# A change to a kernel

A Trainium2 kernel in raw Bass. Each change is traced through the code before it is run; then its result is given, and at the end why.

## The inputs

From the reference program:

~~~python
D_MODEL = 1024
BATCH = 1
SEQ = 512
DEPTH = 1
CTX_LEN = 256
GRID_W = 64
CONV_DIM = D_MODEL
CONV_K = 31
SSM_EXPAND = 2
SSM_INNER = SSM_EXPAND * D_MODEL
SSM_HEAD_DIM = 64
SSM_HEADS = SSM_INNER // SSM_HEAD_DIM
SSM_GROUPS = 8
SSM_HPG = SSM_HEADS // SSM_GROUPS
SSM_STATE = 128
SSM_CONV_K = 5
SSM_CHUNK = 128
SSM_GN = SSM_GROUPS * SSM_STATE
XBC_DIM = SSM_INNER + 2 * SSM_GN
D_FF = 4 * D_MODEL
N_BRANCH = 2
COL_XBC = 0
COL_DT = COL_XBC + XBC_DIM
COL_Z = COL_DT + 2 * SSM_HEADS
COL_GLU = COL_Z + SSM_INNER
COL_GATE = COL_GLU + 2 * CONV_DIM
PROJ_DIM = COL_GATE + N_BRANCH * D_MODEL
EPS = 1e-6
F32 = jnp.float32
_first_inputs = first_inputs
_narrow_inputs = first_inputs
HEAD_DIM = 64
RWKV_HEADS = 8
RWKV_WIDTH = RWKV_HEADS * HEAD_DIM
ATT_Q_HEADS = 8
ATT_KV_HEADS = 2
ATT_GROUP = ATT_Q_HEADS // ATT_KV_HEADS
ATT_WIDTH = ATT_Q_HEADS * HEAD_DIM
KV_WIDTH = ATT_KV_HEADS * HEAD_DIM
WINDOW = 128
BLOCK = 128
DECAY_LORA = 32
ICLR_LORA = 32
GATE_LORA = 96
def setup_inputs(seed=0):
    out = dict(first_inputs(seed))
    for name, value in second_inputs(seed + 1).items():
        if name != "x":
            out[name + "_2"] = value
    for name, value in third_inputs(seed + 2).items():
        if name != "x":
            out[name + "_3"] = value
    return out
def setup_inputs(seed=0):
    import zlib
    import numpy as np
    out = dict(_drawn_inputs(seed))
    spreads = {}
    factors = {'ssm_d': 8.0,
     'gm_ln_g_3': 25.981,
     'gm_ln_b_3': 28.152,
     'gm_b_s_3': 26.518,
     'fox_b_f_3': 48.616,
     'final_norm_g_3': 21.494,
     'ffn_norm_g_3': 3.256,
     'fox_w_o_3': 13.679,
     'ffn_conv_b_3': 3.16,
     'fox_w_qkvf_3': 4.993}
    for name, (base, spread) in spreads.items():
        noise = np.random.default_rng([zlib.crc32(name.encode()), seed]).standard_normal(out[name].shape)
        drawn = base * np.exp(spread * noise) if base else spread * noise
        out[name] = __import__('jax').numpy.asarray(drawn.astype(out[name].dtype))
    for name, factor in factors.items():
        out[name] = (out[name] * factor).astype(out[name].dtype)
    return out
~~~

## The kernel

This version passes the check below. Parts that the changes do not touch are left out, as marked.

~~~python
import math
from contextlib import ExitStack, contextmanager
# ... lines 3 to 8 stand in the diff
P = 128
D = 1024
DB = D // P
T = 512
TC = 256
EPS = 1e-6
RING = 4
SLOT = 2048
class Order:
    def __init__(self, eng, sem):
        self.eng, self.sem, self.n = eng, sem, 0
        self.at = None
# ... lines 21 to 24 left out
    def wait(self, mark):
        if self.at is None:
            self.eng.wait_ge(self.sem, mark)
        else:
            i, base, per = self.at
            self.eng.wait_ge(self.sem, i * per + mark)
    def then(self, ins):
        self.wait(self.tick(ins))
    @contextmanager
    def loop(self, iters, per):
        base = self.n
        with self.eng.Fori(0, iters) as i:
            self.at = (i, base, per)
            yield i
            assert self.n - base == per, (self.n - base, per)
        self.at = None
        self.n = base + per * iters
# ... lines 42 to 49 stand in the diff
        self.sems.append(self.nc.alloc_semaphore(f"{self.name}_{name}"))
        return self.sems[-1]
    def close(self):
        self.nc.clear_and_free_semaphores(self.sems)
        self.nc.all_engine_barrier()
        self.ctx.close()
class Job:
    def __init__(self, w, rhs, kb, cols, parts=1, by="act", m=P, ready=None, tokens=False):
        self.tokens = tokens
        self.ready = ready
        self.w, self.rhs, self.kb, self.cols, self.parts, self.by, self.m = w, rhs, kb, cols, parts, by, m
        self.steps = w.shape[1] // cols * parts
        self.nb = 1 if tokens else max(1, cols // P)
        self.units = self.nb * len(rhs)
        assert kb * cols <= SLOT and kb * P * parts == w.shape[0] and RING % parts == 0
        self.full, self.rest = divmod(self.steps, RING)
    def blocks(self, s):
        return s // self.parts * self.units
class Stream:
    def __init__(self, st, jobs, act_banks, dve_banks):
        self.st, self.jobs = st, jobs
        self.ring = [st.sb(f"weights{s}", [P, SLOT]) for s in range(RING)]
        self.landed = [st.sem(f"weights_landed{s}") for s in range(RING)]
        self.products = st.sem("products_done")
        self.banks = {"act": act_banks, "dve": dve_banks}
        self.emptied = {"act": st.sem("banks_emptied_by_scalar"), "dve": st.sem("banks_emptied_by_vector")}
        step = unit = 0
        done = {"act": 0, "dve": 0}
# ... lines 78 to 84 left out
    def _fill(self, sp, j, s, i, free_at):
        if free_at is not None:
            sp.wait_ge(self.products, free_at)
        group = i * (RING // j.parts) + s // j.parts
        part = s % j.parts
        src = j.w.rearrange("(k p) n -> p k n", p=P)[:, part * j.kb:(part + 1) * j.kb, bass.ds(group * j.cols, j.cols)]
        slot = (j.step0 + s) % RING
        dst = self.ring[slot][:, 0:j.kb * j.cols].rearrange("p (k n) -> p k n", k=j.kb)
        sp.dma_start(dst, src).then_inc(self.landed[slot], 16)
# ... lines 94 to 97 left out
    def load(self, sp, j):
        self.load_first(sp, j)
        self.load_rest(sp, j)
# ... lines 101 to 108 left out
    def _step(self, pe, j, s, i):
        g = j.step0 + s
        slot = g % RING
        pe.wait_ge(self.landed[slot], i * 16 + (g // RING + 1) * 16)
        w = self.ring[slot][:, 0:j.kb * j.cols].rearrange("p (k n) -> p k n", k=j.kb)
        part = s % j.parts
        banks, emptied = self.banks[j.by], self.emptied[j.by]
# ... lines 116 to 132 left out
    def multiply(self, pe, j):
        assert j.full <= 1 or j.blocks(RING) % len(self.banks[j.by]) == 0
        if j.full > 1:
            with pe.Fori(0, j.full) as i:
                for s in range(RING):
                    self._step(pe, j, s, i)
        elif j.full:
            for s in range(RING):
                self._step(pe, j, s, 0)
        for s in range(j.rest):
            self._step_rest(pe, j, s)
    def _step_rest(self, pe, j, s):
        self._step(pe, j, s, j.full)
    def open_banks(self, eng, by):
        eng.sem_inc(self.emptied[by], len(self.banks[by]))
    def _empty(self, eng, j, s, i, take):
        if s % j.parts != j.parts - 1:
            return
        for b in range(j.nb):
            for q in range(len(j.rhs)):
                u = j.blocks(s) + b * len(j.rhs) + q
                banks = self.banks[j.by]
                eng.wait_ge(self.products, i * (RING * j.units) + (j.unit0 + s * j.units + b * len(j.rhs) + q + 1))
                bank = banks[(j.block0 + u) % len(banks)][0:j.m, 0:j.cols if j.tokens else j.rhs[q](0).shape[-1]]
                n = i * (RING // j.parts * j.nb) + (s // j.parts * j.nb + b)
                take(bank, n, q, i, u).then_inc(self.emptied[j.by], 1)
    def empty(self, eng, j, take, order=None, per=0):
        if j.full > 1:
            with (order.loop(j.full, per) if order and per else eng.Fori(0, j.full)) as i:
                for s in range(RING):
                    self._empty(eng, j, s, i, take)
        elif j.full:
            for s in range(RING):
                self._empty(eng, j, s, 0, take)
        for s in range(j.rest):
            self._empty(eng, j, s, j.full, take)
    def wait_emptied(self, eng, j, n=None, extra=0):
        total = j.steps // j.parts * j.units
        k = (total if n is None else n)
        eng.wait_ge(self.emptied[j.by], k + (len(self.banks[j.by]) + j.block0))
class Norm:
    def __init__(self, st, core, name, src, n, bank, work):
        self.core, self.src, self.n, self.bank = core, src, n, bank
        self.squares_buf, self.rms, self.rstd = work
        self.squared, self.summed, self.rooted = (st.sem(f"{name}_{what}") for what in ("squared", "summed", "rooted"))
    @staticmethod
    def work(st):
        return [st.sb(f"squares{k}", [P, T]) for k in range(2)], st.sb("rms", [P, T]), st.sb("rstd", [P, T])
    def squares(self, act, wait):
        for k in range(self.n):
# ... lines 183 to 185 left out
            act.activation(self.squares_buf[k % 2][:], self.src(k), ACT.Square).then_inc(self.squared, 1)
# ... lines 187 to 189 left out
            pe.matmul(self.bank[:, :], self.core.mean_of_width[:], self.squares_buf[k % 2][:],
                      start=k == 0, stop=k == self.n - 1).then_inc(self.summed, 1)
    def root(self, act, eps):
        act.wait_ge(self.summed, self.n)
        act.activation(self.rms[:], self.bank[:, :], ACT.Sqrt, scale=DB / self.n, bias=eps).then_inc(self.rooted, 1)
# ... lines 195 to 200 stand in the diff
    def add(self, name, *pieces):
        n = pieces[0][1].shape[0]
        self.first[name] = self.rows
        for col, ap in pieces:
            done = 0
            while done < n:
                row = self.rows + done
                k = min(n - done, P - row % P)
                self.loads.append((row // P, row % P, k, col, ap[done:done + k, :]))
                done += k
# ... lines 211 to 216 left out
class Core:
    pass
def allocate_core(nc, ctx, ins):
    core = Core()
    core.nc, core.ins = nc, ins
    sb = lambda name, shape: ctx.enter_context(nc.sbuf_tensor(name, shape, F32))
    core.ident = sb("ident", [P, P])
    core.mean_of_width = sb("mean_of_width", [P, P])
    core.mean_of_head = sb("mean_of_head", [P, P])
    core.eps = sb("eps", [P, 1])
    core.resid = sb("resid", [P, DB, T])
# ... lines 228 to 255 left out
    core.columns = sb("columns", [P, par.tiles * P])
    core.mod = sb("mod", [P, 6 * DB, 2])
    core.cond = sb("cond", [P, DB, 2])
    return core
def column(core, name, k=0, n=1):
    first = core.par.first[name]
    if isinstance(k, int):
        return core.columns[:, first + k:first + k + n]
    return core.columns[:, bass.ds(k + first, n)]
def setup_stage(core, x, ctx_in, normed, tok):
    nc, par, ins = core.nc, core.par, core.ins
    st = Stage(nc, "setup")
    raw = st.sb("raw_params", [P, par.tiles, P])
# ... lines 269 to 274 left out
    banks = st.banks(8)
    zeroed, constants, params_in = st.sem("zeroed"), st.sem("constants"), st.sem("params_in")
    tok_in = [st.sem(f"tokens_in{k}") for k in range(2)]
    v_order, a_order = st.sem("vector_order"), st.sem("scalar_order")
# ... lines 279 to 282 left out
    stream = Stream(st, [ada], banks[0:2], banks[2:3])
# ... lines 284 to 288 left out
        def _(sp):
            stream.load_first(sp, ada)
            sp.dma_start(tok[:, 0:4, :], x.rearrange("(b p) d -> p b d", p=P)).then_inc(tok_in[0], 16)
            sp.dma_start(tok[:, 4:6, :], ctx_in.rearrange("(b p) d -> p b d", p=P)).then_inc(tok_in[1], 16)
            stream.load_rest(sp, ada)
# ... lines 294 to 355 left out
            def keep(bank, n, q, i, u):
                return act.activation(core.mod[:, bass.ds(n, 1), :] if not isinstance(n, int) else core.mod[:, n, :],
                                      bank, ACT.Copy)
# ... lines 359 to 391 left out
BB = SSM_GROUPS
# ... lines 393 to 397 left out
COL_GATE = COL_GLU + 2 * D
CONV_K, SHORT_K = 31, 5
SEG = 64
NSEG = T // SEG
PAD, SPAD = CONV_K // 2, SHORT_K // 2
def at(buf, n):
    return buf[:, n:n + 1, :] if isinstance(n, int) else buf[:, bass.ds(n, 1), :]
def projection_stage(core, normed, u, u_dram, xs, bc, bc_dram, cxb, cxb_dram, dt, dta):
    nc, w_in = core.nc, core.ins["w_in"][0]
    st = Stage(nc, "proj")
# ... lines 408 to 416 left out
    RAW = 2
# ... lines 418 to 422 left out
    banks = st.banks(8)
    latents = lambda k: normed[:, k, 0:T]
    context = lambda k: normed[:, k, T:T + TC]
    def steps(w, rhs, by="act"):
        return [Job(w[:, c:c + 256], rhs, DB, 256, by=by) for c in range(0, w.shape[1], 256)]
# ... lines 428 to 436 left out
    stream = Stream(st, [*mixed(glu_b), *mixed(glu_a[s] for s in GLU_ORDER), xj, *mixed(bj), dtj, *mixed(cj)], banks[0:4], banks[4:6])
    padded, conv_done = st.sem("padded"), st.sem("long_conv_order")
    v_conv_done = st.sem("long_conv_of_vector")
    raw_free_l, raw_free_c = st.sem("raw_latents_free"), st.sem("raw_context_free")
    v_order, a_order = st.sem("vector_order"), st.sem("scalar_order")
# ... lines 442 to 464 left out
        def _(pe):
            for j in stream.jobs:
                stream.multiply(pe, j)
# ... lines 468 to 500 left out
                def take(bank, n, q, i, s):
                    act.wait_ge((raw_free_l, raw_free_c)[q], n + (first + 1))
                    raw = (raw_l, raw_c)[q][s // pieces % RAW]
                    return act.activation(raw[:, SPAD:SPAD + bank.shape[-1]], bank, ACT.Copy)
# ... lines 505 to 602 left out
def ssd_stage(core, cum_dram, xs, bc_dram, cxb_dram, dt, dta, normed, ssm_gate):
    nc, w_in = core.nc, core.ins["w_in"][0]
    st = Stage(nc, "ssd")
    H, G, R, N = SSM_HEADS, SSM_GROUPS, SSM_HPG, SSM_N
    W = R * SSM_P
    GB = W // P
    sb = st.sb
# ... lines 610 to 629 left out
    w_z, w_gate = sb("w_z", [P, DB, W]), sb("w_gate", [P, DB, P])
# ... lines 631 to 634 left out
    ones, after, before = mix[:, 4, 0, :], mix[:, 4, 1, :], mix[:, 4, 2, :]
    dta_tm = mix[:, 5, 0:3, :].rearrange("p c (x h) -> p (c x) h", h=2 * H)
    cum_t = mix[0:H, 0:2, :, :].rearrange("h d c t -> h d (c t)")
    banks = st.banks(8)
# ... lines 639 to 655 left out
    v_order, p_order = st.sem("vector_order"), st.sem("pool_order")
# ... lines 657 to 919 left out
def merge_stage(core, normed, ssm_gate, u_dram, y):
    nc, ins = core.nc, core.ins
    st = Stage(nc, "merge")
    resid, mod = core.resid, core.mod
    hidden = st.sb("mlp_hidden", [P, 4 * DB, T])
    conv_gate, merged, u = (hidden[:, k * DB:(k + 1) * DB, :] for k in range(3))
    normed = normed[:, :, 0:T]
    mean = st.sb("mean", [P, T])
    scale2 = st.sb("scale2", [P, DB])
    work = Norm.work(st)
    banks = st.banks(8)
# ... lines 931 to 935 left out
    h_scaled, h_ready, finished = st.sem("h_scaled"), st.sem("h_ready"), st.sem("finished")
    v_order = st.sem("vector_order")
    w_in = ins["w_in"][0]
    def after(sem, per=1):
        return lambda eng, k: eng.wait_ge(sem, (k + 1) * per)
    gate = [Job(w_in[:, c:c + D // 2], [lambda k: normed[:, k, :]], DB, 256, by="act") for c in (COL_GATE, COL_GATE + D // 2)]
# ... lines 942 to 946 left out
    stream = Stream(st, [*gate, conv_out, ssm_out, out, mlp1, mlp2], banks[0:4], banks[4:6])
# ... lines 948 to 951 left out
    with nc.Block() as block:
        @block.sync
        def _(sp):
            sp.dma_start(u, u_dram).then_inc(u_in, 16)
            for j in stream.jobs:
                stream.load(sp, j)
# ... lines 958 to 997 left out
        def _(dve):
# ... lines 999 to 1011 left out
            for k in range(DB):
                dve.scalar_tensor_tensor(u[:, k, :], u[:, k, :], column(core, "conv_ln_w", k), work[2][:], ALU.mult, ALU.mult).then_inc(u_scaled, 1)
            stream.wait_emptied(dve, gate[1])
# ... lines 1015 to 1030 left out
            for k in range(DB):
                dve.scalar_tensor_tensor(normed[:, k, :], resid[:, k, :], scale2[:, k:k + 1], work[2][:], ALU.mult, ALU.mult).then_inc(h_scaled, 1)
# ... lines 1033 to 1039 left out
            for k in range(DB):
                dve.scalar_tensor_tensor(resid[:, k, :], resid[:, k, :], column(core, "final_norm_w", k), work[2][:], ALU.mult, ALU.mult).then_inc(finished, 1)
    st.close()
def first_block(core, scratch):
    nc, ins = core.nc, core.ins
    with ExitStack() as ctx:
        sb = lambda name, shape, stack=ctx: stack.enter_context(nc.sbuf_tensor(name, shape, F32))
        xs, normed, ssm_gate = sb("ssm_x", [P, XB, T]), sb("normed_tokens", [P, DB, T + TC]), sb("ssm_gate", [P, DB, T])
        with ExitStack() as inner:
            dt, dta = (sb(f"ssm_{n}", [2 * SSM_HEADS, T + TC], inner) for n in ("dt", "dt_a"))
            with ExitStack() as proj:
# ... lines 1051 to 1053 left out
                setup_stage(core, ins["x"][0], ins["ctx"][0], normed, tokens)
# ... lines 1055 to 1058 left out
F2B = F2 // P
# ... lines 1060 to 1066 left out
COL_ATT = COL_XG + LORA_G
KVW = 128
COL_GATE2 = COL_ATT + RW + 2 * KVW
GN_EPS = 64e-5
QH, KVH, NEG = 8, 2, -1e30
# ... lines 1072 to 1126 stand in the diff
                for k in range(DB):
                    dve.scalar_tensor_tensor(resid[:, k, :], resid[:, k, :], column(core, final_w, k), work[2][:], ALU.mult, ALU.mult).then_inc(finished, 1)
    st.close()
def each(sem, base=0):
    return lambda eng, k: eng.wait_ge(sem, base + k + 1)
def mix_stage(core, shifted, lora, att, gates_dram, r7, masks):
    nc, ins = core.nc, core.ins
    st = Stage(nc, "mix")
    resid, w_in = core.resid, ins["w_in_2"][0]
    normed = st.sb("normed", [P, DB, T])
    work = Norm.work(st)
# ... lines 1138 to 1143 left out
    banks = st.banks(8)
    small = banks[5:8]
    normed_ready, v_order, a_order, p_order = (st.sem(n) for n in ("normed_ready", "vector_order", "scalar_order", "pool_order"))
# ... lines 1147 to 1152 left out
    ready = lambda pe, k: pe.wait_ge(normed_ready, k + 1)
# ... lines 1154 to 1158 left out
    gate = Job(w_in[:, COL_GATE2:COL_GATE2 + 2 * D], rhs, DB, 256, by="act")
    stream = Stream(st, narrow + [rkv, attj, gate], banks[0:4], [])
    norm = Norm(st, core, "norm", lambda k: resid[:, k, :], DB, banks[4], work)
# ... lines 1162 to 1166 left out
    with nc.Block() as block:
        @block.sync
        def _(sp):
            for w, n in zip(lora_w, ("rwkv_w_lora_up_2", "rwkv_a_lora_up_2", "rwkv_g_lora_up_2")):
                sp.dma_start(w[:], ins[n][0]).then_inc(lora_in, 16)
            for j in stream.jobs:
                stream.load(sp, j)
# ... lines 1174 to 1222 left out
        def _(act):
# ... lines 1224 to 1236 left out
            for q, out, bias in ((0, lw, "rwkv_w0_2"), (1, a, "rwkv_a0_2"), (2, g, None)):
                for b in range(RWB):
                    act.wait_ge(small_done, q * RWB + b + 1)
                    src = small_bank(q * RWB + b)[:, :]
# ... lines 1241 to 1327 left out
    same, full = [place[:, 0, n * P:(n + 1) * P] for n in range(2)], place[:, 0, 2 * P:3 * P]
# ... lines 1329 to 1334 left out
    order.then(pool.affine_select(out=window[:, :, P:2 * P], in_=window[:, :, P:2 * P], compare_op=ALU.is_ge, fill=NEG,
                                  base=0, pattern=[[0, CH], [-1, P]], channel_multiplier=1))
    order.then(pool.affine_select(out=full, in_=full, compare_op=ALU.is_ge, fill=0.0, base=0, pattern=[[1, P]], channel_multiplier=-1))
# ... lines 1338 to 1344 left out
        now, before = same[(n + 1) % 2], same[n % 2]
        order.then(pool.memset(now, 1.0))
        grid = now.rearrange("p (b t) -> p b t", t=m)
        order.then(pool.affine_select(out=grid, in_=grid, compare_op=ALU.is_ge, fill=0.0, base=0, pattern=[[-m, P // m], [0, m]], channel_multiplier=1))
        order.then(pool.affine_select(out=grid, in_=grid, compare_op=ALU.is_ge, fill=0.0, base=m - 1, pattern=[[m, P // m], [0, m]], channel_multiplier=-1))
# ... lines 1350 to 1355 left out
    nc, ins = core.nc, core.ins
    st = Stage(nc, "branch")
    sb = st.sb
# ... lines 1359 to 1385 left out
    banks = st.banks(8)
    w1_bank, t_bank, spare = banks[0:2], banks[2:4], banks[4]
    score_bank, pt_bank, o_bank = banks[5], banks[6], banks[7]
    sem = st.sem
    v_order, p_order = sem("vector_order"), sem("pool_order")
# ... lines 1391 to 1412 left out
        def _(sp):
            sp.dma_start(sinks[:], ins["attn_sinks_2"].to_broadcast([P, QH])).then_inc(sinks_in, 16)
# ... lines 1415 to 1491 left out
                def fill(n):
                    if 4 <= n < 7:
                        pe.wait_ge(token_major, i * 3 + (n - 3))
                    elif n >= 7:
                        pe.wait_ge(masked, i * NP + (n - 6))
                    return fill_bank(n)
# ... lines 1498 to 1695 left out
    nc, ins = core.nc, core.ins
    st = Stage(nc, "join")
    resid = core.resid
# ... lines 1699 to 1702 left out
    banks = st.banks(8)
    gn_bank = banks[6:8]
    gates_in, v_order, made = st.sem("gates_in"), st.sem("vector_order"), st.sem("eps_made")
# ... lines 1706 to 1710 left out
    stream = Stream(st, [attn, rwkv, out], banks[0:4], banks[4:6])
    with nc.Block() as block:
        @block.sync
        def _(sp):
            stream.load(sp, attn)
            sp.dma_start(gates[:], gates_dram).then_inc(gates_in, 16)
            for j in stream.jobs[1:]:
                stream.load(sp, j)
        @block.gpsimd
        def _(pool):
            pool.memset(eps[:], GN_EPS).then_inc(made, 1)
# ... lines 1722 to 1737 left out
        def _(act):
            for b in range(RWB):
                act.wait_ge(centered, b + 1)
                act.activation(sq[:, b, :], y[:, b, :], ACT.Square).then_inc(squared, 1)
            act.wait_ge(made, 1)
            for b in range(RWB):
                act.wait_ge(var, b + 1)
                act.activation(sq[:, b, :], gn_bank[b % 2][:, :], ACT.Sqrt, bias=eps[:]).then_inc(rooted, 1)
            stream.open_banks(act, "act")
            stream.empty(act, attn, lambda bank, n, q, i, s: act.activation(merged[:, n, :], bank, ACT.Copy))
# ... lines 1748 to 1772 left out
def second_block(core, gates_dram):
    nc, ins = core.nc, core.ins
    swiglu_stage(core, "swiglu1", "ffn1_norm_2", ins["ffn1_w_gate_2"][0], ins["ffn1_w_up_2"][0], ins["ffn1_w_down_2"][0])
    with ExitStack() as ctx:
        sb = lambda name, shape: ctx.enter_context(nc.sbuf_tensor(name, shape, F32))
        y, y_att = sb("log_decay_then_y", [P, RWB, T]), sb("exp_minus_then_attention", [P, RWB, T])
        bonus, g = sb("rwkv_bonus", [P, RWB, T]), sb("rwkv_gate", [P, RWB, T])
        with ExitStack() as inner:
# ... lines 1781 to 1788 left out
            with nc.sbuf_tensor("lora", [P, 3, T + 1], F32) as lora:
# ... lines 1790 to 1798 left out
FB3 = F3 // P
FH = 16
NEG3 = -1e30
def normed_residual(dve, order, norm, core, normed, weight, ready, first=0):
    norm.inverse(dve, order)
    for k in range(DB):
        dve.scalar_tensor_tensor(normed[:, k, :], core.resid[:, k, :], column(core, weight, first + k), norm.rstd[:],
                                 ALU.mult, ALU.mult).then_inc(ready, 1)
def gating_stage(core):
    nc, ins = core.nc, core.ins
    st = Stage(nc, "gating")
    sb, sem = st.sb, st.sem
    resid = core.resid
    normed = sb("normed", [P, DB, T])
# ... lines 1813 to 1818 left out
    STEPS = E3 // 256
    part = sb("partial_sums", [P, CH, STEPS])
    mean, var, rstd, eps = sb("mean", [P, CH]), sb("variance", [P, CH]), sb("v_rstd", [P, CH]), sb("ln_eps", [P, 1])
    work = Norm.work(st)
    banks = st.banks(8)
    normed_ready, v_order, a_order = sem("normed_ready"), sem("vector_order"), sem("scalar_order")
# ... lines 1825 to 1832 left out
    stream = Stream(st, [vj, uj, out], banks[0:4], banks[4:6])
    norm = Norm(st, core, "norm", lambda k: resid[:, k, :], DB, banks[6], work)
    s_banks = banks[6:8]
    with nc.Block() as block:
        @block.sync
        def _(sp):
            sp.dma_start(w_s[:], ins["gm_w_s_3"][0].rearrange("g t s -> t g s")).then_inc(w_in_sem, 16)
            stream.load(sp, vj)
            sp.dma_start(ln_g[:], ins["gm_ln_g_3"].to_broadcast([P, E3])).then_inc(small_in, 16)
            sp.dma_start(ln_b[:], ins["gm_ln_b_3"].to_broadcast([P, E3])).then_inc(small_in, 16)
            sp.dma_start(b_s[:].rearrange("p g t -> p (g t)"), ins["gm_b_s_3"].rearrange("l g t -> l (g t)").to_broadcast([P, GROUPS3 * P])).then_inc(small_in, 16)
            stream.load(sp, uj)
            stream.load(sp, out)
        @block.gpsimd
        def _(pool):
            pool.memset(eps[:], LN_EPS).then_inc(masked, 1)
            pool.wait_ge(w_in_sem, 16)
            pool.affine_select(out=w_s[:], in_=w_s[:], compare_op=ALU.is_ge, fill=0.0, base=0, pattern=[[0, GROUPS3], [-1, P]],
                               channel_multiplier=1).then_inc(masked, 1)
# ... lines 1852 to 1871 left out
        def _(act):
# ... lines 1873 to 1878 left out
            for half in range(2):
                act.wait_ge(w_turned, half + 1)
                act.activation(w_t[:, 4 * half:4 * half + 4, :], banks[7][:, :].rearrange("p (g t) -> p g t", g=4), ACT.Copy).then_inc(w_taken, 1)
# ... lines 1882 to 1885 left out
        def _(dve):
# ... lines 1887 to 1892 left out
            for c in range(CH):
                dve.tensor_scalar(v[:, c, :], v[:, c, :], mean[:, c:c + 1], None, ALU.subtract).then_inc(mean_ready, 1)
# ... lines 1895 to 1915 left out
                dve.tensor_tensor(u[:, n, :], u[:, n, :], s_sum, ALU.mult).then_inc(us_ready, 1)
            stream.empty(dve, out, lambda bank, n, q, i, s: dve.tensor_tensor(at(resid, n), bank.unsqueeze(1), at(resid, n), ALU.add))
    st.close()
def conv_ffn_stage(core, layer):
    nc, ins = core.nc, core.ins
# ... lines 1921 to 1991 stand in the diff
    st = Stage(nc, "fox")
    sb, sem = st.sb, st.sem
    resid, w = core.resid, ins["fox_w_qkvf_3"][0]
    DH = D // FH
    normed = sb("normed", [P, DB, T])
# ... lines 1997 to 2010 left out
    work = Norm.work(st)
    banks = st.banks(8)
    normed_ready, v_order, made = sem("normed_ready"), sem("vector_order"), sem("constants")
# ... lines 2014 to 2020 left out
    fj = Job(w[:, 3 * D:3 * D + FH], rhs, DB, FH, by="act", m=FH, ready=lambda pe, kb: pe.wait_ge(normed_ready, kb + 1))
# ... lines 2022 to 2024 left out
    out = Job(ins["fox_w_o_3"][0], [lambda kb: o_t[:, kb, :]], DB, 256, by="dve", ready=lambda pe, kb: pe.wait_ge(o_taken, kb + 1))
    stream = Stream(st, [fj, qj, kj, vj, out], banks[0:4], banks[4:6])
    norm = Norm(st, core, "norm", lambda kb: resid[:, kb, :], DB, banks[6], work)
# ... lines 2028 to 2033 left out
        def _(sp):
            for j in (fj, qj):
                stream.load(sp, j)
            sp.wait_ge(cum_ready, 1)
            sp.dma_start(cum_dram, cum[:]).then_inc(cum_out, 16)
            stream.load(sp, kj)
            sp.wait_ge(cum_out, 16)
            sp.dma_start(cum_k[:].rearrange("p h t -> p (h t)"), cum_dram.rearrange("(o h) t -> o (h t)", o=1).to_broadcast([P, FH * T])).then_inc(spread, 16)
            for j in (vj, out):
                stream.load(sp, j)
# ... lines 2044 to 2189 left out
    st = Stage(nc, "finish")
    resid = core.resid
    normed = st.sb("normed", [P, DB, T])
    out = st.sb("out", [P, CH, D])
    work = Norm.work(st)
    banks = st.banks(5)
    normed_ready, v_order, turned, taken, sent = (st.sem(n) for n in ("normed_ready", "vector_order", "turned", "taken", "sent"))
    norm = Norm(st, core, "norm", lambda k: resid[:, k, :], DB, banks[4], work)
    with nc.Block() as block:
        @block.sync
        def _(sp):
            for c in range(CH):
                sp.wait_ge(taken, 2 * (c + 1))
                sp.dma_start(result[c * P:(c + 1) * P, :], out[:, c, :]).then_inc(sent, 16)
            sp.wait_ge(sent, 16 * CH)
# ... lines 2205 to 2217 left out
        def _(act):
            norm.squares(act, lambda eng, k: None)
            norm.root(act, core.eps[:])
            for n in range(2 * CH):
                c, half = divmod(n, 2)
                act.wait_ge(turned, n + 1)
                act.activation(out[:, c, half * T:(half + 1) * T], banks[n % 4][:, :], ACT.Copy).then_inc(taken, 1)
        @block.vector
        def _(dve):
            order = Order(dve, v_order)
            normed_residual(dve, order, norm, core, normed, "final_norm_g_3", normed_ready)
# ... lines 2229 to 2242 left out
        core = allocate_core(nc, ctx, ins)
# ... lines 2244 to 2251 left out
    arrays, ins = {}, {}
# ... lines 2253 to 2255 left out
        ins[name] = nc.dram_tensor(f"in_{name}", array.shape, mybir.dt.from_np(array.dtype), kind="ExternalInput").ap()
# ... lines 2257 to 2260 left out
~~~

## The check

Each version is built for the chip and then run in the instruction-level simulator with its race detector on. The run must end, and the outputs must be finite and agree with the reference within bounds. A version can fail by a data race, a semaphore race, a deadlock, NaN or inf, wrong values, a read of memory that it has not written, or a refusal by the build. The simulator fills memory that was never written with NaN and refuses most reads of bytes that still belong to an earlier tile.

## Change 1, to the kernel above

~~~diff
--- before.py
+++ after.py
@@ -3,6 +3,7 @@
 import concourse.bass as bass
 from concourse import mybir
 F32 = mybir.dt.float32
+F32R = mybir.dt.float32r
 ALU = mybir.AluOpType
 ACT = mybir.ActivationFunctionType
 AX = mybir.AxisListType
@@ -42,8 +43,12 @@
 class Stage:
     def __init__(self, nc, name):
         self.nc, self.name, self.ctx, self.sems = nc, name, ExitStack(), []
-    def sb(self, name, shape):
-        return self.ctx.enter_context(self.nc.sbuf_tensor(f"{self.name}_{name}", shape, F32))
+    def sb(self, name, shape, dtype=F32):
+        return self.ctx.enter_context(self.nc.sbuf_tensor(f"{self.name}_{name}", shape, dtype))
+    def sb_twice(self, name, shape):
+        with self.nc.sbuf_tensor(f"{self.name}_{name}", shape, F32) as whole:
+            pass
+        return whole, self.sb(f"{name}_low", shape, F32R)
     def banks(self, n):
         return [self.ctx.enter_context(self.nc.psum_tensor(f"{self.name}_bank{k}", [P, 512], F32)) for k in range(n)]
     def sem(self, name):
@@ -195,6 +200,128 @@
     def inverse(self, dve, order):
         dve.wait_ge(self.rooted, 1)
         order.then(dve.reciprocal(self.rstd[:], self.rms[:]))
+class SplitStream:
+    STEP, AHEAD = 2, 2
+    def __init__(self, st, jobs, act_banks, dve_banks):
+        self.jobs = jobs
+        self.ring, self.low = zip(*(st.sb_twice(f"weights{s}", [P, SLOT]) for s in range(RING)))
+        self.high = [st.sb(f"weights_high{s}", [P, SLOT], F32R) for s in range(self.AHEAD)]
+        self.landed = [st.sem(f"weights_landed{s}") for s in range(RING)]
+        self.products, self.high_done, self.low_done = st.sem("products_done"), st.sem("weights_high"), st.sem("weights_low")
+        self.banks = {"act": act_banks, "dve": dve_banks}
+        self.emptied = {"act": st.sem("banks_emptied_by_scalar"), "dve": st.sem("banks_emptied_by_vector")}
+        self.total, done = 0, {"act": 0, "dve": 0}
+        for j in jobs:
+            j.step0, j.block0 = self.total, done[j.by]
+            self.total += j.steps
+            done[j.by] += j.steps // j.parts * j.units
+            assert self.STEP % j.units == 0 and len(j.rhs) == 1
+    def steps(self, eng, j, body, order=None, per=0):
+        full = j.full - (j is self.jobs[-1])
+        if full > 1:
+            with (order.loop(full, per) if order and per else eng.Fori(0, full)) as i:
+                for s in range(RING):
+                    body(i, s)
+        for n in range(0 if full == 1 else full * RING, j.steps):
+            body(n // RING, n % RING)
+    def _step(self, j, i, s, ahead=0):
+        g = j.step0 + s + ahead
+        if isinstance(i, int) and i * RING + g >= self.total:
+            return None
+        return g
+    def _width(self, j, i, g):
+        if isinstance(i, int):
+            j = [job for job in self.jobs if job.step0 <= i * RING + g][-1]
+        else:
+            assert j is self.jobs[-1] or j.rest >= self.AHEAD or len({job.kb * job.cols for job in self.jobs}) == 1
+        return j.kb * j.cols
+    def load(self, sp):
+        for j in self.jobs:
+            def fill(i, s, j=j):
+                g = self._step(j, i, s)
+                if not isinstance(i, int) or i * RING + g >= RING:
+                    sp.wait_ge(self.products, i * (RING * self.STEP) + (g - RING + 1) * self.STEP)
+                group, part = i * (RING // j.parts) + s // j.parts, s % j.parts
+                src = j.w.rearrange("(k p) n -> p k n", p=P)[:, part * j.kb:(part + 1) * j.kb, bass.ds(group * j.cols, j.cols)]
+                dst = self.ring[g % RING][:, 0:j.kb * j.cols].rearrange("p (k n) -> p k n", k=j.kb)
+                sp.dma_start(dst, src).then_inc(self.landed[g % RING], 16)
+            if j is self.jobs[0]:
+                for s in range(RING):
+                    fill(0, s)
+                with sp.Fori(1, j.full) as i:
+                    for s in range(RING):
+                        fill(i, s)
+                for s in range(j.rest):
+                    fill(j.full, s)
+            else:
+                self.steps(sp, j, fill)
+    def split_high(self, act, j, i, s, ahead=None):
+        ahead = self.AHEAD if ahead is None else ahead
+        g = self._step(j, i, s, ahead)
+        if g is None:
+            return
+        act.wait_ge(self.landed[g % RING], i * 16 + (g // RING + 1) * 16)
+        if not isinstance(i, int) or i * RING + g >= self.AHEAD:
+            act.wait_ge(self.products, i * (RING * self.STEP) + (g - self.AHEAD + 1) * self.STEP)
+        n = self._width(j, i, g)
+        act.activation(self.high[g % self.AHEAD][:, 0:n], self.ring[g % RING][:, 0:n], ACT.Copy).then_inc(self.high_done, 1)
+    def split_low(self, dve, j, i, s, ahead=None):
+        ahead = self.AHEAD if ahead is None else ahead
+        g = self._step(j, i, s, ahead)
+        if g is None:
+            return
+        dve.wait_ge(self.high_done, i * RING + (g + 1))
+        n = self._width(j, i, g)
+        dve.tensor_tensor(self.low[g % RING][:, 0:n], self.ring[g % RING][:, 0:n], self.high[g % self.AHEAD][:, 0:n].bitcast(F32),
+                          ALU.subtract).then_inc(self.low_done, 1)
+    def multiply(self, pe, j):
+        def body(i, s):
+            g = self._step(j, i, s)
+            pe.wait_ge(self.low_done, i * RING + (g + 1))
+            parts = [b[:, 0:j.kb * j.cols].rearrange("p (k n) -> p k n", k=j.kb) for b in (self.high[g % self.AHEAD], self.low[g % RING])]
+            w_high, w_low = parts
+            part = s % j.parts
+            banks = self.banks[j.by]
+            for b in range(j.nb):
+                n = j.block0 + j.blocks(s) + b
+                if part == 0:
+                    pe.wait_ge(self.emptied[j.by], i * j.blocks(RING) + (n + 1))
+                out = banks[n % len(banks)]
+                for k in range(j.kb):
+                    if j.ready and isinstance(i, int) and i == 0 and s < j.parts and b == 0:
+                        j.ready(pe, part * j.kb + k)
+                    x_high, x_low = j.rhs[0](part * j.kb + k)
+                    first, last = part == 0 and k == 0, part == j.parts - 1 and k == j.kb - 1
+                    cols = slice(b * P, b * P + P)
+                    pe.matmul(out[:, :], w_high[:, k, cols], x_low, start=first, stop=False)
+                    pe.matmul(out[:, :], w_low[:, k, cols], x_high, start=False, stop=False)
+                    ins = pe.matmul(out[:, :], w_high[:, k, cols], x_high, start=False, stop=last)
+                ins.then_inc(self.products, self.STEP // j.units)
+        if j.ready:
+            for s in range(RING):
+                body(0, s)
+            full = j.full - (j is self.jobs[-1])
+            if full > 1:
+                with pe.Fori(1, full) as i:
+                    for s in range(RING):
+                        body(i, s)
+            for n in range(max(full, 1) * RING, j.steps):
+                body(n // RING, n % RING)
+        else:
+            self.steps(pe, j, body)
+    def open_banks(self, eng, by):
+        eng.sem_inc(self.emptied[by], len(self.banks[by]))
+    def empty(self, eng, j, i, s, take):
+        if s % j.parts != j.parts - 1:
+            return
+        for b in range(j.nb):
+            u = j.blocks(s) + b
+            eng.wait_ge(self.products, i * (RING * self.STEP) + ((j.step0 + s) * self.STEP + (b + 1) * self.STEP // j.units))
+            banks = self.banks[j.by]
+            n = i * (RING // j.parts * j.nb) + (s // j.parts * j.nb + b)
+            take(banks[(j.block0 + u) % len(banks)][:, :], n, i, u).then_inc(self.emptied[j.by], 1)
+    def wait_emptied(self, eng, j, n=None):
+        eng.wait_ge(self.emptied[j.by], (j.steps // j.parts * j.units if n is None else n) + (len(self.banks[j.by]) + j.block0))
 class Params:
     def __init__(self):
         self.rows, self.first, self.loads = 0, {}, []
@@ -1072,55 +1199,96 @@
 LEVELS = (2, 4, 8, 16, 32)
 NH = RW // HEAD
 GB2 = 2 * DB
+class SplitOperand:
+    def __init__(self, st, name, blocks):
+        self.whole, self.low = st.sb_twice(name, [P, blocks, T])
+        self.high = st.sb(f"{name}_high", [P, blocks, T], F32R)
+        self.high_done, self.low_done = st.sem(f"{name}_high"), st.sem(f"{name}_low")
+    def round(self, act, n):
+        act.activation(at(self.high, n), at(self.whole, n), ACT.Copy).then_inc(self.high_done, 1)
+    def rest(self, eng, n):
+        eng.wait_ge(self.high_done, n + 1)
+        eng.tensor_tensor(at(self.low, n), at(self.whole, n), at(self.high, n).bitcast(F32), ALU.subtract).then_inc(self.low_done, 1)
+    def parts(self, k):
+        return self.high[:, k, :], self.low[:, k, :]
+    def ready(self, pe, k):
+        pe.wait_ge(self.low_done, k + 1)
 def swiglu_stage(core, name, norm_w, w_gate, w_up, w_down, final_w=None):
     nc = core.nc
     st = Stage(nc, name)
     resid = core.resid
-    normed = st.sb("normed", [P, DB, T])
-    hidden = st.sb("hidden", [P, F2B, T])
+    normed, hidden = SplitOperand(st, "normed", DB), SplitOperand(st, "hidden", F2B)
     work = Norm.work(st)
     banks = st.banks(8)
-    normed_ready, finished, v_order = st.sem("normed_ready"), st.sem("finished"), st.sem("vector_order")
-    gate = Job(w_gate, [lambda k: normed[:, k, :]], DB, 256, by="act", ready=lambda pe, k: pe.wait_ge(normed_ready, k + 1))
-    up = Job(w_up, [lambda k: normed[:, k, :]], DB, 256, by="dve")
-    down = Job(w_down, [lambda k: hidden[:, k, :]], F2B // 2, P, parts=2, by="dve")
-    stream = Stream(st, [gate, up, down], banks[0:4], banks[4:6])
+    normed_whole, finished, v_order = st.sem("normed_whole"), st.sem("finished"), st.sem("vector_order")
+    gate = Job(w_gate, [normed.parts], DB, 256, by="act", ready=normed.ready)
+    up = Job(w_up, [normed.parts], DB, 256, by="dve")
+    down = Job(w_down, [hidden.parts], F2B // 2, P, parts=2, by="dve", ready=hidden.ready)
+    stream = SplitStream(st, [gate, up, down], banks[0:4], banks[4:6])
     norm = Norm(st, core, "norm", lambda k: resid[:, k, :], DB, banks[6], work)
     final = Norm(st, core, "final", lambda k: resid[:, k, :], DB, banks[6], work)
     with nc.Block() as block:
         @block.sync
         def _(sp):
-            for j in stream.jobs:
-                stream.load(sp, j)
+            stream.load(sp)
+        @block.gpsimd
+        def _(pool):
+            for k in range(DB):
+                normed.rest(pool, k)
         @block.tensor
         def _(pe):
             norm.sums(pe)
-            stream.multiply(pe, gate)
-            stream.multiply(pe, up)
-            stream.wait_emptied(pe, up)
-            stream.multiply(pe, down)
+            for j in stream.jobs:
+                stream.multiply(pe, j)
             if final_w:
                 final.sums(pe)
         @block.scalar
         def _(act):
             norm.squares(act, lambda eng, k: None)
+            stream.split_high(act, gate, 0, 0, ahead=0)
             norm.root(act, core.eps[:])
             stream.open_banks(act, "act")
-            stream.empty(act, gate, lambda bank, n, q, i, s: act.activation(at(hidden, n), bank.unsqueeze(1), ACT.Silu))
+            stream.split_high(act, gate, 0, 1, ahead=0)
+            for k in range(DB):
+                act.wait_ge(normed_whole, k + 1)
+                normed.round(act, k)
+            def gate_step(i, s):
+                stream.empty(act, gate, i, s, lambda bank, n, i, u: act.activation(at(hidden.whole, n), bank.unsqueeze(1), ACT.Silu))
+                stream.split_high(act, gate, i, s)
+            def up_step(i, s):
+                stream.split_high(act, up, i, s)
+                for b in range(up.nb):
+                    n = i * (RING * up.nb) + (s * up.nb + b)
+                    stream.wait_emptied(act, up, n + 1)
+                    hidden.round(act, n)
+            stream.steps(act, gate, gate_step)
+            stream.steps(act, up, up_step)
+            stream.steps(act, down, lambda i, s: stream.split_high(act, down, i, s))
             if final_w:
                 final.squares(act, lambda eng, k: stream.wait_emptied(eng, down, k + 1))
                 final.root(act, core.eps[:])
         @block.vector
         def _(dve):
             order = Order(dve, v_order)
+            stream.split_low(dve, gate, 0, 0, ahead=0)
             norm.inverse(dve, order)
             for k in range(DB):
-                dve.scalar_tensor_tensor(normed[:, k, :], resid[:, k, :], column(core, norm_w, k), work[2][:], ALU.mult, ALU.mult).then_inc(normed_ready, 1)
+                dve.scalar_tensor_tensor(normed.whole[:, k, :], resid[:, k, :], column(core, norm_w, k), work[2][:], ALU.mult, ALU.mult).then_inc(normed_whole, 1)
+            stream.split_low(dve, gate, 0, 1, ahead=0)
             stream.open_banks(dve, "dve")
+            stream.steps(dve, gate, lambda i, s: stream.split_low(dve, gate, i, s))
             stream.wait_emptied(dve, gate)
-            stream.empty(dve, up, lambda bank, n, q, i, s: dve.tensor_tensor(at(hidden, n), bank.unsqueeze(1), at(hidden, n), ALU.mult))
-            stream.empty(dve, down, lambda bank, n, q, i, s: dve.scalar_tensor_tensor(
-                at(resid, n), bank.unsqueeze(1), 0.5, at(resid, n), ALU.mult, ALU.add))
+            def up_step(i, s):
+                stream.empty(dve, up, i, s, lambda bank, n, i, u: dve.tensor_tensor(at(hidden.whole, n), bank.unsqueeze(1), at(hidden.whole, n), ALU.mult))
+                stream.split_low(dve, up, i, s)
+                for b in range(up.nb):
+                    hidden.rest(dve, i * (RING * up.nb) + (s * up.nb + b))
+            def down_step(i, s):
+                stream.empty(dve, down, i, s, lambda bank, n, i, u: dve.scalar_tensor_tensor(
+                    at(resid, n), bank.unsqueeze(1), 0.5, at(resid, n), ALU.mult, ALU.add))
+                stream.split_low(dve, down, i, s)
+            stream.steps(dve, up, up_step)
+            stream.steps(dve, down, down_step)
             if final_w:
                 final.inverse(dve, order)
                 stream.wait_emptied(dve, down)
@@ -1921,71 +2089,98 @@
     st = Stage(nc, f"conv_ffn{layer}")
     sb, sem = st.sb, st.sem
     resid = core.resid
-    normed = sb("normed", [P, DB, T])
-    hidden = sb("hidden", [P, FB3, T])
+    normed, hidden = SplitOperand(st, "normed", DB), SplitOperand(st, "hidden", FB3)
     RAW, TAPS = 4, 3
     raw = [sb(f"gate_raw{n}", [P, 1, T + TAPS - 1]) for n in range(RAW)]
     work = Norm.work(st)
     banks = st.banks(8)
-    normed_ready, v_order, padded = sem("normed_ready"), sem("vector_order"), sem("padded")
+    normed_whole, v_order, padded = sem("normed_whole"), sem("vector_order"), sem("padded")
     raw_free, conv_done, silu_done = sem("raw_free"), sem("conv_done"), sem("silu_done")
-    rhs = [lambda k: normed[:, k, :]]
-    gate = Job(ins["ffn_w_gate_3"][layer], rhs, DB, 256, by="act", ready=lambda pe, k: pe.wait_ge(normed_ready, k + 1))
-    up = Job(ins["ffn_w_up_3"][layer], rhs, DB, 256, by="dve")
-    down = Job(ins["ffn_w_down_3"][layer], [lambda k: hidden[:, k, :]], FB3, P, by="dve")
-    stream = Stream(st, [gate, up, down], banks[0:4], banks[4:6])
+    gate = Job(ins["ffn_w_gate_3"][layer], [normed.parts], DB, 256, by="act", ready=normed.ready)
+    up = Job(ins["ffn_w_up_3"][layer], [normed.parts], DB, 256, by="dve")
+    down = Job(ins["ffn_w_down_3"][layer], [hidden.parts], FB3, P, by="dve", ready=hidden.ready)
+    stream = SplitStream(st, [gate, up, down], banks[0:4], banks[4:6])
     norm = Norm(st, core, "norm", lambda k: resid[:, k, :], DB, banks[6], work)
+    block_of = lambda j, i, s, b: i * (RING * j.nb) + (s * j.nb + b)
     with nc.Block() as block:
         @block.sync
         def _(sp):
-            for j in stream.jobs:
-                stream.load(sp, j)
+            stream.load(sp)
         @block.gpsimd
         def _(pool):
             for b in raw:
                 pool.memset(b[:, :, 0:TAPS - 1], 0.0).then_inc(padded, 1)
+            for k in range(DB):
+                normed.rest(pool, k)
         @block.tensor
         def _(pe):
             norm.sums(pe)
-            stream.multiply(pe, gate)
-            stream.multiply(pe, up)
-            stream.wait_emptied(pe, up)
-            stream.multiply(pe, down)
+            for j in stream.jobs:
+                stream.multiply(pe, j)
         @block.scalar
         def _(act):
             norm.squares(act, lambda eng, k: None)
+            stream.split_high(act, gate, 0, 0, ahead=0)
             norm.root(act, core.eps[:])
             stream.open_banks(act, "act")
-            def keep(bank, n, q, i, s):
+            stream.split_high(act, gate, 0, 1, ahead=0)
+            for k in range(DB):
+                act.wait_ge(normed_whole, k + 1)
+                normed.round(act, k)
+            def keep(bank, n, i, u):
                 act.wait_ge(raw_free, n + 1)
-                return act.activation(raw[s % RAW][:, :, TAPS - 1:], bank.unsqueeze(1), ACT.Copy)
-            stream.empty(act, gate, keep)
-            for n in range(FB3):
-                act.wait_ge(conv_done, n + 1)
-                act.activation(hidden[:, n, :], hidden[:, n, :], ACT.Silu).then_inc(silu_done, 1)
+                return act.activation(raw[u % RAW][:, :, TAPS - 1:], bank.unsqueeze(1), ACT.Copy)
+            def gate_step(i, s):
+                stream.empty(act, gate, i, s, keep)
+                stream.split_high(act, gate, i, s)
+            def up_step(i, s):
+                blocks = [block_of(up, i, s, b) for b in range(up.nb)]
+                for n in blocks:
+                    act.wait_ge(conv_done, n + 1)
+                    act.activation(at(hidden.whole, n), at(hidden.whole, n), ACT.Silu).then_inc(silu_done, 1)
+                stream.split_high(act, up, i, s)
+                for n in blocks:
+                    stream.wait_emptied(act, up, n + 1)
+                    hidden.round(act, n)
+            stream.steps(act, gate, gate_step)
+            stream.steps(act, up, up_step)
+            stream.steps(act, down, lambda i, s: stream.split_high(act, down, i, s))
         @block.vector
         def _(dve):
             order = Order(dve, v_order)
-            normed_residual(dve, order, norm, core, normed, "ffn_norm_g_3", normed_ready, layer * DB)
+            stream.split_low(dve, gate, 0, 0, ahead=0)
+            norm.inverse(dve, order)
+            for k in range(DB):
+                dve.scalar_tensor_tensor(normed.whole[:, k, :], resid[:, k, :], column(core, "ffn_norm_g_3", layer * DB + k), work[2][:], ALU.mult, ALU.mult).then_inc(normed_whole, 1)
+            stream.split_low(dve, gate, 0, 1, ahead=0)
             stream.open_banks(dve, "dve")
             dve.sem_inc(raw_free, RAW)
             dve.wait_ge(padded, RAW)
-            per = RING * gate.nb
-            with order.loop(gate.full, per * TAPS) as i:
-                for b in range(per):
-                    n = i * per + b
-                    dve.wait_ge(stream.emptied["act"], i * per + (b + 1 + len(banks[0:4])))
-                    tap = lambda k: raw[b % RAW][:, :, k:k + T]
+            def gate_step(i, s):
+                for b in range(gate.nb):
+                    n = block_of(gate, i, s, b)
+                    stream.wait_emptied(dve, gate, n + 1)
+                    buf = raw[(s * gate.nb + b) % RAW]
                     w = lambda k: column(core, "ffn_conv_w_3", n + (layer * TAPS + k) * FB3)
-                    out = at(hidden, n)
-                    order.then(dve.tensor_scalar(out, tap(0), w(0), column(core, "ffn_conv_b_3", n + layer * FB3), ALU.mult, ALU.add))
-                    order.then(dve.scalar_tensor_tensor(out, tap(1), w(1), out, ALU.mult, ALU.add))
-                    order.then(dve.scalar_tensor_tensor(out, tap(2), w(2), out, ALU.mult, ALU.add))
+                    out = at(hidden.whole, n)
+                    order.then(dve.tensor_scalar(out, buf[:, :, 0:T], w(0), column(core, "ffn_conv_b_3", n + layer * FB3), ALU.mult, ALU.add))
+                    for k in range(1, TAPS):
+                        order.then(dve.scalar_tensor_tensor(out, buf[:, :, k:k + T], w(k), out, ALU.mult, ALU.add))
                     dve.sem_inc(raw_free, 1)
                     dve.sem_inc(conv_done, 1)
-            dve.wait_ge(silu_done, FB3)
-            stream.empty(dve, up, lambda bank, n, q, i, s: dve.tensor_tensor(at(hidden, n), bank.unsqueeze(1), at(hidden, n), ALU.mult))
-            stream.empty(dve, down, lambda bank, n, q, i, s: dve.tensor_tensor(at(resid, n), bank.unsqueeze(1), at(resid, n), ALU.add))
+                stream.split_low(dve, gate, i, s)
+            def up_step(i, s):
+                dve.wait_ge(silu_done, block_of(up, i, s, up.nb))
+                stream.empty(dve, up, i, s, lambda bank, n, i, u: dve.tensor_tensor(at(hidden.whole, n), bank.unsqueeze(1), at(hidden.whole, n), ALU.mult))
+                stream.split_low(dve, up, i, s)
+                for b in range(up.nb):
+                    hidden.rest(dve, block_of(up, i, s, b))
+            def down_step(i, s):
+                stream.empty(dve, down, i, s, lambda bank, n, i, u: dve.tensor_tensor(at(resid, n), bank.unsqueeze(1), at(resid, n), ALU.add))
+                stream.split_low(dve, down, i, s)
+            stream.steps(dve, gate, gate_step, order, RING * gate.nb * TAPS)
+            stream.steps(dve, up, up_step)
+            stream.steps(dve, down, down_step)
     st.close()
 def fox_stage(core, cum_dram):
     nc, ins = core.nc, core.ins
~~~

### Trace

1. Hunks in diff order.
   - `F32R` is added.
   - `Stage.sb` takes a dtype. `sb_twice` opens a tensor, closes it, then opens `_low` with the same shape.
   - `SplitStream` adds ring/low (4 aliased slots), `high` (2 buffers), semaphores `landed`, `high_done`, `low_done`, `products`, `emptied`, and three matmuls per k.
   - `SplitOperand` adds whole/low aliased plus `high`, with two semaphores.
   - `swiglu_stage` moves to these, with Pool computing normed's low part.
   - `conv_ffn_stage` does the same and moves Silu into `up_step`.

2. Aliasing in `sb_twice`. Could `low` land elsewhere than `whole`? The closed tensor frees P x n x 4 bytes, and the next allocation has the same size because F32R is also 4 bytes. A scoped allocator hands back the same bytes. If it did not, `whole` would overlap later buffers; the allocator itself is not printed. Each byte is written under `whole` (DMA, DVE or ACT) before any read under `whole`, and under `low` by the subtraction before PE reads it. The subtraction is elementwise over identical patterns in place, so every element is read before its own write.

3. Sizes. `Job` asserts `kb * cols <= SLOT`. For conv, the old loop ran only `gate.full` rounds, so FB3 is a multiple of 8 and at most 16. The swiglu width F2 is not printed; for a symbolic step `_width` asserts that the job is the last one, `rest >= AHEAD` or equal widths. F2B = 22 is a sample consistent with that: gate has 11 steps (full 2, rest 3), up 11, down 16, total 38. Under that sample the bytes are hidden 90112, normed 32768, ring 32768, high 16384, work 8192, resid 16384 and small constants about 2000, so about 198600 per partition. The Trainium skill puts usable SBUF near 208 KiB (212992), leaving about 14000 for `columns` and the unseen core tensors. The exact total cannot be formed.

4. Loading. First trips: `fill(0, s)` for s = 0..3 has no wait. Then `Fori(1, 2)`: i=1, s=0 waits products >= 8 + (0-4+1)*2 = 2, which is step 0 finished. At i=1, s=3 the wait is 8. Tail i=2, s=0 (step 8) waits 16 - 6 = 10, which is step 4 done. Up's first step 11 waits (11-3)*2 = 16, step 7 done. A slot is therefore refilled after PE has read its low part, and PE waited on `low_done`, so DVE is finished too.

5. Product counts. A 256-wide step has two units with 1 increment each. A down step has one unit with increment 2//1 = 2. Each step adds 2. `empty` on down at i=0, s=1 waits (22+1)*2 + 2 = 48, the end of step 23, which closes part 1. Counts agree.

6. `high` reuse. Step r waits products >= (r-1)*2, that is, step r-2 finished. At gate i=0, s=0, g=2: wait 2. Middle, i=1, s=2 is step 6 and splits step 8: wait 8 + (4-1)*2 = 14, step 6 done. DVE also read `high` of step 6 before that, since PE needed its `low_done`. Ends: down's symbolic loop has `full` = 3, reaching at most 22 + 11 + 2 = 35 < 38; static n = 14, 15 return None on both ACT and DVE. Both engines issue the same sequence, so `high_done` matches.

7. Widths across jobs. The symbolic gate loop reaches step 9 < 11, still gate. The static tail at n = 9, 10 of up reaches 22, 23 and selects down's width through `step0 <= i*RING+g`. With conv at FB3 = 16 the widths are 2048 everywhere. The assertion covers the remaining case.

8. PE banks. Wait `emptied >= i*blocks(RING) + n + 1`; `open_banks` seeds 4 or 2. Up block 2 needs emptied 3, so block 0 must have been evacuated from the two-bank pair. Down's `block0` = 22 gives banks[0], and emptied 23 at its start means block 20 was evacuated. `start` is true only for the very first matmul (part 0, k 0), and `stop` for the last; the group stays in one bank across both parts, and the neighbouring group uses another bank. The Trainium skill's rule that `first_mm` clears the whole bank is therefore harmless here.

9. Could startup deadlock? ACT: squares, high 0, root, high 1, round normed. DVE: low 0 (waits `high_done` 1, raised by high 0), inverse (after root), normed.whole, low 1. PE: sums, then low_done 1 and `normed.ready`. Pool waits only on ACT's rounds. Sums precede the weight work and depend only on squares. No cycle forms.

10. Could the up phase deadlock? At up s, ACT splits step s+2 after products of s; PE has low s from two trips earlier. DVE empties s, increments `emptied`, subtracts s+2, then waits for `hidden.high_done`, which ACT produces after that `emptied`. Each wait points backwards. In conv, ACT's Silu precedes and needs `conv_done`, which DVE finished in its gate loop; `silu_done` wait is i*8 + 2s + 2, matching 2 per step.

11. Same-engine hazards. The Trainium skill says program order on VectorE does not protect a read after write. DVE's product into `hidden.whole` and its later `rest` are separated by `high_done`, raised by ACT after that product's `emptied`. ACT's Silu and `round` are separated by DVE's product. Conv taps keep `order.then`; per trip 4*2*3 = 24 equals `RING * gate.nb * TAPS`. `raw` index u % 4 matches `(s*nb+b) % RAW`, and `raw_free` opens at 4.

12. Removed `stream.wait_emptied(pe, up)` before down: its work passes to `hidden.ready`, `low_done >= k+1`. For s=0 it covers k 0..10 and for s=1 k 11..21; `body(0, s)` is static, so the condition `i == 0 and s < j.parts` fires. Conv has parts 1 and waits all 16 in s=0. The removed `silu_done >= FB3` becomes per-step waits.

13. Operands. High and low are both F32R on both matmul sides, and the copies and subtractions write F32R tensors directly. Pool touches SBUF only. Output is F32 PSUM of 512 columns, one bank. Three of the four split products leave out only low times low, a small term.

14. Weighing. Counts, slots and waits close. Riskiest is the aliased `whole`/`low` pair, ordered by `eng.wait_ge(self.high_done, n + 1)` and by `pe.wait_ge(self.low_done, ...)`; residual doubts are the builder's treatment of a closed handle and the unseen part of the space total. The forecast is a pass.

Verdict before the run: it passes the check (chance of passing: 77 in 100).

### Result

The version passed the check.

## Why change 1 passed

A near version read memory that it had not written, or went out of bounds:

~~~text
RuntimeError: Attempt to read data for sbuf tensor swiglu1_weights2 (id: 101) accessed memory that's potentially conflicting with
  - swiglu1_weights2_low (line 47, 
~~~

From that version to this one:

~~~diff
--- before.py
+++ after.py
@@ -230,4 +230,10 @@
             return None
         return g
+    def _width(self, j, i, g):
+        if isinstance(i, int):
+            j = [job for job in self.jobs if job.step0 <= i * RING + g][-1]
+        else:
+            assert j is self.jobs[-1] or j.rest >= self.AHEAD or len({job.kb * job.cols for job in self.jobs}) == 1
+        return j.kb * j.cols
     def load(self, sp):
         for j in self.jobs:
@@ -258,5 +264,6 @@
         if not isinstance(i, int) or i * RING + g >= self.AHEAD:
             act.wait_ge(self.products, i * (RING * self.STEP) + (g - self.AHEAD + 1) * self.STEP)
-        act.activation(self.high[g % self.AHEAD][:], self.ring[g % RING][:], ACT.Copy).then_inc(self.high_done, 1)
+        n = self._width(j, i, g)
+        act.activation(self.high[g % self.AHEAD][:, 0:n], self.ring[g % RING][:, 0:n], ACT.Copy).then_inc(self.high_done, 1)
     def split_low(self, dve, j, i, s, ahead=None):
         ahead = self.AHEAD if ahead is None else ahead
@@ -265,5 +272,7 @@
             return
         dve.wait_ge(self.high_done, i * RING + (g + 1))
-        dve.tensor_tensor(self.low[g % RING][:], self.ring[g % RING][:], self.high[g % self.AHEAD][:].bitcast(F32), ALU.subtract).then_inc(self.low_done, 1)
+        n = self._width(j, i, g)
+        dve.tensor_tensor(self.low[g % RING][:, 0:n], self.ring[g % RING][:, 0:n], self.high[g % self.AHEAD][:, 0:n].bitcast(F32),
+                          ALU.subtract).then_inc(self.low_done, 1)
     def multiply(self, pe, j):
         def body(i, s):
~~~

The pass most easily breaks at the pair from `sb_twice`: `ring` and `low` name the same slot bytes. The message shows the rule: a read of `swiglu1_weights2` is refused where bytes still belong to `swiglu1_weights2_low`.

`fill` rewrites only `self.ring[g % RING][:, 0:j.kb * j.cols]`. Gate and up in `swiglu_stage` use 8 * 256 = 2048 columns. `down` uses `F2B // 2` times 128, which depends on F2 (not printed). Where it is below 2048, the slot's tail keeps the last subtraction's `low` values.

The near version copied and subtracted `self.ring[g % RING][:]`, so it would read that tail under the `ring` name. The message does not name the instruction; the likely one is the ACT copy in `split_high` for the first `down` step. Slot 2 fits if `down` starts at a step with remainder 2 modulo 4, as step 22 in the trace's sample does.

`n = self._width(j, i, g)` with `[:, 0:n]` confines both reads to the columns that `fill` has just written. For a static step `_width` takes the job of the step being split, so the tail of up, which prepares `down` steps, uses `down`'s width. `multiply` was already limited to `j.kb * j.cols`.

On a chip. No chip run of this version is shown, and a pass in the simulator leaves that open.

The trace in hindsight. Step 7 comes nearest: it checks that tail steps 22 and 23 select `down`'s width. It treats this as width agreement and never says what a wider read would meet. Step 2 states the needed condition, "Each byte is written under `whole`", but does not tie it to `[:, 0:n]` or to a narrower `down` fill.

Recounted: 38 steps, waits 2, 8, 10, 16, 14 and 48, reach 35, and 24 taps agree.

Steps 3 to 8 and 12 rest on the sample F2B = 22, with F2 unprinted; conv's 16 is likewise a sample. Step 2 leaves the allocator unseen and step 3 the space total. The pass settles that the builder accepts the closed handle and that the buffers fit.

To carry over. When two tensor names share a slot's bytes and jobs fill different widths of it, check that every read under the first name is cut to the columns its latest fill wrote, also where one job's tail prepares the next job's steps.
